# A change to a kernel

A Trainium2 kernel in raw Bass. Each change is traced through the code before it is run; then its result is given, and at the end why.

## The inputs

From the reference program:

~~~python
D_MODEL = 1024
BATCH = 1
SEQ = 256
DEPTH = 1
HEAD_DIM = 64
RWKV_HEADS = 6
RWKV_W = RWKV_HEADS * HEAD_DIM
D_DECAY_LORA = 64
D_AAA_LORA = 64
D_GATE_LORA = 128
RWKV_SPLITS = (RWKV_W, RWKV_W, RWKV_W, D_DECAY_LORA, D_AAA_LORA, D_GATE_LORA)
RWKV_COLS = sum(RWKV_SPLITS)
GN_EPS = 64e-5
NSA_Q_HEADS = 6
NSA_KV_GROUPS = 2
NSA_Q_PER_KV = NSA_Q_HEADS // NSA_KV_GROUPS
NSA_W = NSA_Q_HEADS * HEAD_DIM
NSA_KV_W = NSA_KV_GROUPS * HEAD_DIM
NSA_N_BRANCH = 3
NSA_SPLITS = (NSA_W,) + (NSA_KV_W,) * 6 + (NSA_Q_HEADS * NSA_N_BRANCH,)
NSA_COLS = sum(NSA_SPLITS)
CMP_LEN = 32
CMP_STRIDE = 16
CMP_HIDDEN = 128
SEL_LEN = 64
SEL_TOPK = 16
WINDOW = 512
Q_BLOCK = 64
FORCED_BONUS = 1e3
NEG_INF = -1e30
S5_GROUPS = 16
S5_CH = 16
S5_W = S5_GROUPS * S5_CH
S5_STATE = 64
DT_MIN = 0.001
DT_MAX = 0.1
D_MIX = RWKV_W + NSA_W + S5_W
N_IN = RWKV_COLS + NSA_COLS + S5_W
D_FF = 2816
CONV_W = 3
PLE_DIM = 256
NORM_EPS = 1e-6
DEPTH_2 = 2
N_POOL_LAYERS = DEPTH_2 // 2
ATTN_BLOCK = 128
def setup_inputs(seed=0):
    out = dict(first_inputs(seed))
    for name, value in second_inputs(seed + 1).items():
        if name != "x":
            out[name + "_2"] = value
    return out
def setup_inputs(seed=0):
    import zlib
    import numpy as np
    out = dict(_drawn_inputs(seed))
    spreads = {}
    factors = {'post_mix_norm': 3.738,
     'pre_ffn_norm': 3.498,
     'post_ffn_norm': 4.765,
     'rw_k_k': 7.73,
     'rw_k_a': 4.228,
     'rw_gn_w': 4.828,
     'rw_gn_b': 4.522,
     'cmp_pe_k': 64.0,
     'cmp_pe_v': 8.0,
     's5_lam_re': 64.0,
     's5_lam_im': 25.6,
     's5_log_dt': 26.544,
     's5_b_re': 36.896,
     's5_b_im': 35.752,
     's5_c_re': 36.808,
     's5_c_im': 36.28,
     'conv_b': 3.578,
     'ple_norm': 8.0,
     'ada_b_2': 3.27,
     'norm1_g_2': 7.089,
     'norm2_g_2': 4.892,
     'pool_scale_2': 3.654,
     'kv_norm_g_2': 8.0,
     'kv_ada_b_2': 8.0,
     'ffn_conv_b_2': 8.0}
    for name, (base, spread) in spreads.items():
        noise = np.random.default_rng([zlib.crc32(name.encode()), seed]).standard_normal(out[name].shape)
        drawn = base * np.exp(spread * noise) if base else spread * noise
        out[name] = __import__('jax').numpy.asarray(drawn.astype(out[name].dtype))
    for name, factor in factors.items():
        out[name] = (out[name] * factor).astype(out[name].dtype)
    return out
~~~

## The kernel

This version passes the check below. Parts that the changes do not touch are left out, as marked.

~~~python
import itertools
import math
from contextlib import ExitStack
import concourse.bass as bass
from concourse import mybir
F32 = mybir.dt.float32
F32R = mybir.dt.float32r
ALU = mybir.AluOpType
ACT = mybir.ActivationFunctionType
AX = mybir.AxisListType
P = 128
T = 256
D = 1024
KT = D // P
FF = 2816
FT = FF // P
HD = 64
BANKS = 8
SLOTS = 6
SLOT = 2048
# ... lines 21 to 54 left out
def two_block_kernel(nc, a, out):
    ctx = ExitStack()
    with ctx:
# ... lines 58 to 86 left out
        block3 = sb("block3", 3)
        block2 = sb("block2", 2)
        row_ok = sb("row_ok", 2)
        par = sb("par", 6 * P + 8)
        dt_rows = sb("dt_rows", 2)
        dt_wide = sb("dt_wide", P)
        drv = sb("drv", 32)
        cond = sb("cond", KT)
        first_gain = sb("first_gain", KT)
        gain_rows = sb("gain_rows", P, KT)
        mod = sb("mod", 112)
        gsc = sb("gsc", 40)
        pT = shaped(sb("pT", 2 * T), 2, T)
        h = shaped(sb("h", KT * T), KT, T)
        rs = sb("rs", 16)
        gn_small = shaped(sb("gn_small", 24), 2, 3, 2, 2)
        HN, ARENA0, ARENA = SLOTS * SLOT, SLOTS * SLOT + 2 * KT * T, 27520
        def place(name, off, dtype, *dims):
            with ExitStack() as brief:
                if off:
                    brief.enter_context(nc.sbuf_tensor(name + "_offset", [P, off], F32))
                flat = brief.enter_context(nc.sbuf_tensor(name, [P, math.prod(dims)], dtype))
            return shaped(flat, *dims)
# ... lines 110 to 117 stand in the diff
            n = math.prod(dims)
            assert off + n <= ARENA, (off, dims)
            flat = arena[:, off:off + n]
            return flat if len(dims) == 1 else shaped(flat, *dims)
        def parts(name, off, *dims):
            assert off + math.prod(dims) <= ARENA
            return place(name, ARENA0 + off, F32R, *dims)
        banks = ctx.enter_context(nc.psum_tensor("banks", [P, BANKS, 512], F32))
        xtok = at(0, 2, D)
        stage = at(2048, 6, P)
        ptok = at(2816, 2, T)
        zs = at(0, RW_TILES, T)
        kcs = at(2816, 4, T)
        kd = at(3840, 4, T)
        qT = at(4864, 3, T)
        vtok = at(5632, 2, T)
        gate = at(6144, 2, 18)
        uT = at(6208, 2, T)
        lora_w = at(6720, 384)
        g2_w = at(7104, 384)
        cw2 = at(7488, 3, HD)
        M0 = 7680
        tabC, tabS = at(M0, 8, T), at(M0 + 2048, 8, T)
# ... lines 141 to 158 left out
        otok = at(M0 + 14480, 2, 384)
        chid = at(NB, P)
        hid = at(NB + 768, 2, 32)
        kcT = at(NB + 896, 2, NCMP)
        vbd = at(NB + 928, 2, 3, HD)
        csc = at(NB + 1312, 2, 6, 32)
        cst = at(NB + 1696, 2, 4, 6)
        nst = at(NB + 1744, 4, 4, 2)
        cpt = (at(M0 + 14032, 2, P), at(NB + P, 2, P))
        hidv = at(M0 + 14288, 2, 3, 32)
        W = [at(M0 + 768 * i, 3, T) for i in range(12)]
        TM = [[at(M0 + 768 * i, 2, 3, P) for i in range(6)] + [at(M0 + 15360 + 768 * i, 2, 3, P) for i in range(3)],
              [at(o, 2, 3, P) for o in (2816, 3584, 4352, 5664, 6432, M0 + 17664, M0 + 18432)] +
              [place("hn_a", HN, F32, 2, 3, P), place("hn_b", HN + KT * T, F32, 2, 3, P)]]
        KEEP = [[at(M0 + 12288 + 768 * i, 2, 3, P) for i in range(4)],
                [TM[0][4], TM[0][5], TM[1][7], at(768, 2, 3, P)]]
        tok4 = [at(M0 + 9216, 4, 3, P), at(5664, 4, 3, P)]
        AM = [at(M0 + 10752, 3, 2, P), place("am_1", HN + KT * T, F32, 3, 2, P)]
        AU = [at(M0 + 11520, 3, 2, P), at(1536, 3, 2, P)]
        EB, HB = at(M0, 4, 3, P), at(M0 + 1536, 4, 3, P)
        ST = at(2816, 7, 3, P)
        Pend = at(5632, 3, 8)
        assert M0 + 17664 <= ARENA
# ... lines 182 to 189 stand in the diff
        assert 13312 + FT * T <= HI0
        ct = at(5632, 2, 2, T)
        eT = at(8192, KT, T)
        eb, sqb, yb = at(6656, KT, T), at(8704, KT, T), at(10752, KT, T)
        pu = at(10240, KT, T)
        pv = at(12288, 2, D)
        dk, dv, dq = at(0, 2, 6, T), at(3072, 2, 2, 3, T), at(6144, 2, 6, T)
        late_sums = at(0, 512)
        dsc = [shaped(late[:, 6 * T:9 * T], 2, 3 * P), at(9216, 2, 6 * P)]
        dpt = [(at(18808, 3, P), shaped(late[:, 9 * T:9 * T + 3 * P], 3, P)), (at(10752, 6, P), at(11520, 6, P))]
        attn = at(12288, KT, T)
        dst = at(14336, 4, 3, 2)
        hn2 = at(14400, KT, T)
        hn2_lo, hn2_hi = parts("hn2_lo", 14400, KT, T), parts("hn2_hi", 16448, KT, T)
        assert 18496 + 39 * KT <= 18808 and 18808 + 3 * P <= HI0
        late_pad = at(18496, KT, 39)
        outt = at(0, 2, D)
        dint = at(12288, 2, T)
        wide_sb = at(12800, T)
        def rows(x, pat, **k):
            return x.rearrange(pat, **k)
        vecs = [("pre_mix", rows(a["pre_mix_norm"], "l (j p) -> (l j) p", p=P)),
                ("post_mix", rows(a["post_mix_norm"], "l (j p) -> (l j) p", p=P)),
# ... lines 213 to 256 left out
        def kmaj(w, c0, c1, k0=0, k1=KT):
            return w.rearrange("(k p) n -> p k n", p=P)[:, k0:k1, c0:c1]
# ... lines 259 to 293 left out
        for f in range(3):
# ... lines 295 to 298 left out
            for m in range(4):
                for i in range(3):
                    chunk_src["down", f, m, i] = k256(ffn_down[f], m, 8 * i, min(8 * i + 8, FT))
# ... lines 302 to 320 left out
        psum_ready = sem("psum_ready")
# ... lines 322 to 334 left out
        def given_back(job):
# ... lines 336 to 347 left out
            if job[0] == "uu" and job[1] > 0:
                return sem("act_split"), FT * job[1] + job[2] + 1
# ... lines 350 to 356 left out
        def half_no(x, f, j):
            return 2 * (FT - 2) * (f - 1) + 4 * (j // 2 - 1) + 2 * x + j % 2 + 1
# ... lines 359 to 375 left out
        conv_base = [0, 2 * FT, 3 * FT]
# ... lines 377 to 387 left out
        def _(pe):
# ... lines 389 to 458 left out
                    n, m = src.shape[0], src.shape[1]
                    last = nc.tensor.transpose(b[0:m, off:off + n], src, ident[0:n, 0:n])
                    off += n
                close(last)
            def tile(job, key, c0, rhs, part=0, kts=KT, m=P, first=None, n=T):
                b = opened(job)
                w = chunk(key)[part]
                for k in range(kts):
                    if first:
                        first(k)
                    l = w[:, k, c0:c0 + m]
                    last = mm(b[0:m, 0:n], l, rhs[:, k, :], start=(k == 0), stop=(k == kts - 1))
                close(last)
            def three_passes(o, w, x, start, stop):
                (w_lo, w_hi), (x_lo, x_hi) = w, x
                mm(o, w_hi, x_hi, start=start, stop=False)
                mm(o, w_hi, x_lo, start=False, stop=False)
                return mm(o, w_lo, x_hi, start=False, stop=stop)
            def two_passes(b, w, pair, high, start, stop):
                w_lo, w_hi = w
                mm(b, w_hi, pair, start=start, stop=False, skip_group_check=True)
                return mm(b[:, T:2 * T], w_lo, high, start=False, stop=stop, skip_group_check=True)
            def paired_tile(job, key, c0):
# ... lines 482 to 488 stand in the diff
                b = opened(job)
                w = chunk(key)
                for k in range(KT):
                    last = three_passes(b[0:m, 0:T], [v[:, k, c0:c0 + m] for v in w], [v[:, k, :] for v in x],
                                        k == 0, k == KT - 1)
                close(last)
            def split_rows(job, outs, key, x):
                b = opened(job)
                w = chunk(key)
                for cols_, cut in outs:
                    for k in range(KT):
                        last = three_passes(b[:, cols_], [v[:, k, cut] for v in x], [v[:, k, :] for v in w],
                                            k == 0, k == KT - 1)
                close(last)
            def steadied(o, n):
                for _ in range(n):
                    mm(o[:, 0:T], steady[:, :], steady[:, :].unsqueeze(1).broadcast_to([P, 2, P]))
            def first_tiles(rnd, jobs, x, ks=tuple(range(KT)), ms=None, norm=None, idle=0):
                low, high = x
                todo = []
                if norm is not None:
                    b_ms = opened(("ms", norm[0]))
                for job, key, c0 in jobs:
                    b = opened(job)[:, 0:T]
                    todo.append((b, [v[:, :, c0:c0 + P] for v in chunk(key)]))
                steadied(todo[0][0], idle)
                for n, k in enumerate(ks):
                    pe.wait_ge(sem("x_high"), KT * (rnd + 1) + n + 1)
                    for b, (w_lo, w_hi) in todo:
                        mm(b, w_hi[:, k, :], high[:, k, :], start=(n == 0), stop=False)
                        mm(b, w_lo[:, k, :], high[:, k, :], start=False, stop=False)
                for t, (b, (_, w_hi)) in enumerate(todo):
                    for n, k in enumerate(ks):
                        if t == 0:
                            pe.wait_ge(sem("x_split"), KT * (rnd + 1) + n + 1)
                        if t == 0 and n == KT - 1 and norm is not None:
                            mean_square_of(norm[0], b_ms, norm[1], (0,))
                        if t == len(todo) - 1 and n == KT - 1 and ms is not None:
                            gathered(ms)
                        last = mm(b, w_hi[:, k, :], low[:, k, :], start=False, stop=(n == KT - 1))
                    close(last, 2 if ms is not None and t == len(todo) - 1 else 1)
# ... lines 530 to 556 left out
            def projection(rnd, name, key, x, ms=None, ks=tuple(range(KT)), idle=0):
                tiles = [((name, m), (key, m // 2), 128 * (m % 2)) for m in range(8)]
                first_tiles(rnd, tiles[:4], x, ks, ms[0] if ms else None, idle=idle)
                for t in tiles[4:7]:
                    split_tile(*t, x)
                if ms is None:
                    split_tile(*tiles[7], x)
                    return
                last_tile(tiles[7][0], tiles[7][1], x, ms)
# ... lines 566 to 583 left out
            def ada(n=1):
                for _ in range(n):
                    if ada_left:
# ... lines 587 to 589 left out
                        first, final = i == group[0], i == group[-1]
                        if first:
# ... lines 592 to 596 left out
                        for k in range(KT):
# ... lines 598 to 602 left out
                            last = mm(banks[q:q + 32, ADA_BANK, :], x, w[:, k % 4, :],
                                      start=(first and k < 4), stop=(final and k >= 4), tile_position=(0, q),
# ... lines 605 to 628 left out
            xz = (hn_lo, hn_hi)
            zt = [(("rw", i) if i < 11 else ("q", i - 11), ("in", i // 2), 128 * (i % 2)) for i in range(14)]
            todo = []
            for job, key, c0 in zt[:2]:
                b = opened(job)[:, 0:T]
                todo.append((b, [v[:, :, c0:c0 + P] for v in chunk(key)]))
            for k in range(KT):
                pe.wait_ge(sem("x_high"), k + 1)
                for b, (_, w_hi) in todo:
                    mm(b, w_hi[:, k, :], hn_hi[:, k, :], start=(k == 0), stop=False)
            for k in range(KT):
                pe.wait_ge(sem("x_split"), k + 1)
                for b, (_, w_hi) in todo:
                    mm(b, w_hi[:, k, :], hn_lo[:, k, :], start=False, stop=False)
# ... lines 643 to 717 left out
            def compressed_scores():
# ... lines 719 to 721 left out
                for s in range(2):
                    halves = [opened(("cs", s, x)) for x in range(2)]
                    for i in range(3):
                        for x, b in enumerate(halves):
# ... lines 726 to 832 left out
            def gram(name, s):
                lw, rw = {"N": (7, 6), "L": (6, 7), "MT": (8, 6), "Rb": (7, 9), "Rk": (8, 9)}[name]
                cut = slice(s * P, s * P + P)
                halves = [(opened((name, s, p)), slice(64 * p, 64 * p + 64)) for p in range(2)]
                for c in range(3):
                    for b, q in halves:
# ... lines 839 to 999 left out
            for c, b in enumerate(gw_banks):
                for s in range(2):
                    for p in range(2):
                        last = mm(b[p * HD:p * HD + HD, s * P:s * P + P],
                                  gn_small[:, 1, c, s, p:p + 1].broadcast_to([P, HD]), ident[:, :])
                close(last)
            def spread_kept(i):
                kept = [held_back() for _ in range(4)]
                for x in range(3):
                    numbered(("xs", i, x), kept[x])
                numbered(("wd", i), kept[3])
                pe.wait_ge(sem("rs_small"), NORM_ORDER.index(i) + 1)
                for s in range(2):
                    last = mm(banks[:, kept[3], s * P:s * P + P], rs_of(i)[:, 2 + s:3 + s].broadcast_to([P, P]), ident[:, :])
                close(last, 4)
                return kept
            projection(0, "out", "out", (hn_lo, hn_hi), (1, sqb), (3, 4, 5, 6, 7, 0, 1, 2))
            ple(2)
            kept = spread_kept(1)
            down_used = [0]
            def last_turn(s, k):
                pe.wait_ge(sem("h_gained"), k + 1)
                o = P * (k % 4)
# ... lines 1023 to 1032 stand in the diff
                    turn_of[0] = kept[0]
                    spread(2, False)
                    ada_columns()
                for t in tiles[begin:]:
                    if f:
                        paired_tile(*t)
                    else:
                        split_tile(*t, (hn_lo, hn_hi))
                for m in range(4):
                    if f == 0 and m == 2:
                        b = opened(("ms", 4))
                        pe.wait_ge(sem("eb_sum"), 1)
                        for s in range(2):
                            last = mm(b[:, s:s + 1], hn[:, 0, s * P:s * P + P], ones_mean[:, 0:1], start=(s == 0),
                                      skip_group_check=True)
                        close(last)
                    if f == 0 and m == 3:
                        spread(4, False)
                    if m == 0:
                        gathered(ms[0])
                    outs = [opened(("down", f, 2 * m + i)) for i in range(2)]
                    if m == 3:
                        current_job = current[0]
                        b_ms = opened(("ms", ms[0]))
                        current[0] = current_job
                    for c in range(3):
                        key = ("down", f, m, c)
                        w = chunk(key)
                        n = chunk_src[key][0].shape[1]
                        for i in range(2):
                            for k in range(n):
                                t = 8 * c + k
                                if m == 0 and i == 0:
# ... lines 1066 to 1072 stand in the diff
                                                        t == 0, t == FT - 1)
                            if c == 2:
                                close(last, 2 if m == i == 0 else 1)
                        if f == 2 and (m, c) == (3, 1):
                            current_job = current[0]
                            for x in range(2):
                                for s in range(2):
                                    last_banks[s, x] = opened(("fin", s, x))
                            current[0] = current_job
                            for k in (0, 1, 2, 4, 5):
                                for s in range(2):
                                    last_turn(s, k)
                        if c < 2:
                            last.then_inc(sem("down_used"), 1)
                            down_used[0] += 1
                            chunk_used[key] = (sem("down_used"), down_used[0])
                            used_at[key] = job_no["down", f, 2 * m] - 0.5
                if f < 2:
                    mean_square_of(ms[0], b_ms, ms[1], (0, 6, 7))
                    spread(ms[0])
                else:
                    mean_square_of(ms[0], b_ms, ms[1], (0, 6))
                    for s in range(2):
                        last_turn(s, 6)
# ... lines 1097 to 1102 left out
            ffn(0, 1, (3, sqb))
            projection(2, "pg", "pleg", (hn_lo, hn_hi), (5, sqb), idle=13)
# ... lines 1105 to 1125 left out
            tiles = [(("pi", m), ("pin", m // 2), 128 * (m % 2)) for m in range(8)]
            first_tiles(3, tiles[:4], (hn_lo, hn_hi), idle=9)
            split_tile(*tiles[4], (hn_lo, hn_hi))
            pe.wait_ge(sem("bands_ready"), 1)
            grouped(0)
            split_tile(*tiles[5], (hn_lo, hn_hi))
            grouped(1)
            pooled(0)
            split_tile(*tiles[6], (hn_lo, hn_hi))
            pooled(1)
            grouped(2)
            split_tile(*tiles[7], (hn_lo, hn_hi))
# ... lines 1138 to 1142 left out
            def keys(c, br, i):
                key, off = (("kv", 4 * br), 128 * i) if c == 0 else (("kv", 4 * br + c, i), 0)
                split_tile(("dk", c, br, i), key, off, (hn_lo, hn_hi))
# ... lines 1146 to 1148 left out
            def values(c, br, s):
                b = opened(("dv", c, br, s))
                w = chunk(("kv", 12 + 4 * br + c))
                for k in range(KT):
                    last = three_passes(b[:, 0:T], [v[:, k, s * P:s * P + P] for v in (hn_lo, hn_hi)],
# ... lines 1154 to 1215 left out
            first_tiles(6, [(("dk", 0, br, i), ("kv", 4 * br), 128 * i) for br in range(2) for i in range(2)],
                        (hn_lo, hn_hi), idle=8)
# ... lines 1218 to 1228 left out
            def out_passes(m, bank, ks):
                w = chunk(("do", m // 2))
                cut = slice(128 * (m % 2), 128 * (m % 2) + 128)
                for k in ks:
                    last = three_passes(banks[:, bank, 0:T], [v[:, k, cut] for v in w], (hn_lo[:, k, :], hn_hi[:, k, :]),
# ... lines 1234 to 1237 left out
                pe.wait_ge(sem("x_high"), KT * 9 + 6)
# ... lines 1239 to 1262 left out
            pe.wait_ge(sem("x_high"), KT * 10)
# ... lines 1264 to 1268 left out
            split_tile(("dw", 6), ("do", 3), 0, (hn_lo, hn_hi))
            last_tile(("dw", 7), ("do", 3), (hn_lo, hn_hi), (8, hn2))
# ... lines 1271 to 1325 left out
        def _(pool):
# ... lines 1327 to 1448 left out
            def attention_low(ks):
                for k in ks:
                    pool.wait_ge(sem("x_high"), KT * 9 + k + 1)
                    led.emit(g.tensor_tensor(hn_lo[:, k, :], attn[:, k, :], hn_hi[:, k, :].bitcast(F32), ALU.subtract),
# ... lines 1453 to 1456 left out
            for k in range(1, KT):
                pool.wait_ge(sem("squares"), square_base[2] + k + 1)
                led.emit(g.tensor_tensor(sqb[:, 0, :], sqb[:, 0, :], sqb[:, k, :], ALU.add),
# ... lines 1460 to 1463 left out
            for n, (l, sc, gn) in enumerate(((0, 1, cols("norm1", 8)), (0, 4, cols("norm2", 8)), (2, 1, cols("kv_norm", 8)),
                                             (1, 1, cols("norm1", 8, 8)))):
                c0 = 48 * l + 8 * sc
                led.emit(g.tensor_scalar(gsc[:, 8 * n:8 * n + 8], mod[:, c0:c0 + 8], 1.0, None, ALU.add))
# ... lines 1468 to 1479 left out
        def _(dve):
# ... lines 1481 to 1520 left out
                dve.wait_ge(sem("x_high"), KT + n + 1)
# ... lines 1522 to 1557 left out
                        dve.wait_ge(sem("x_high"), KT * (rnd + 1) + k + 1)
# ... lines 1559 to 1579 left out
            scaled_parts(0, lambda k: first_gain[:, k:k + 1], -1, hn_hi, hn_lo, sem("x_scaled"),
# ... lines 1581 to 1887 left out
            for k in range(3, 8):
                low_part(k - 3, hn_lo[:, k, :], hn[:, k, :], hn_hi[:, k, :])
# ... lines 1890 to 1947 left out
                stt(gw[c], gw[c], col("gn_b", c), W[11][:, c, :], ADD, ADD)
            settle()
            for c in range(3):
                tt(gw[c], gw[c], W[10][:, c, :], MUL, sem("mix_rw"))
            for c in range(3):
                low_part(5 + c, hn_lo[:, c, :], gw[c], hn_hi[:, c, :])
            def add_normed_split(i, gain, y, rnd, high, low, next_gain=None):
                wide, x = norm_scale(i)
                scaled = []
                for k in range(KT + 2):
                    if k < KT:
                        if k >= 3:
                            dve.wait_ge(sem("x_split"), KT * (rnd + 1) + k - 2)
                        stt(x[k % 3], y[:, k, :], col(gain, k), wide, MUL, MUL)
                        scaled.append(led.count["dve_own"])
                    if 1 <= k <= KT:
                        own_done(scaled[k - 1])
                        tt(x[(k - 1) % 3], h[:, k - 1, :], x[(k - 1) % 3], ADD, sem("h_ready"))
                    if k >= 2:
                        dve.wait_ge(sem("h_copied"), KT * (rnd - 1) + k - 1)
                        if next_gain is None:
                            tt(low[:, k - 2, :], x[(k - 2) % 3], high[:, k - 2, :].bitcast(F32), SUB, sem("x_split"))
                        else:
# ... lines 1971 to 1976 stand in the diff
                    return bank_of(("ug", f, j))[:, T:2 * T] if f == 0 else bank_of(("uu", f, j))[:, 0:T]
                def joined(x, j):
                    b = take((("ug", "uu")[x], f, j))
                    dve.wait_ge(sem("half_copied"), half_no(x, f, j))
                    tt(b[:, 0:T], b[:, T:2 * T], ct[:, j % 2, 1, :], ADD, sem("half_joined"))
                def product(j):
                    u = j % 2
                    if f and j > 1:
                        joined(1, j)
                        settle()
                    dve.wait_ge(sem("gate_act"), FT * f + j + 1)
                    if f:
                        take(("uu", f, j))
                    else:
                        placed(("uu", f, j))
                    other, y = ct[:, u, 1 if f == 0 else 0, :], in_psum(j)
                    tt(act_hi[:, j, :], other, y, MUL)
                    tt(y, other, y, MUL, sem("act_ready"))
                def act_low(j):
                    dve.wait_ge(sem("act_ready"), FT * f + j + 1)
                    tt(act_lo[:, j, :], in_psum(j), act_hi[:, j, :].bitcast(F32), SUB, sem("act_split"))
                def convolved(x, j, between=None):
                    nm = ("ug", "uu")[x]
# ... lines 2000 to 2018 left out
                for j in range(0, FT, 2):
# ... lines 2020 to 2031 left out
                act_low(FT - 1)
# ... lines 2033 to 2041 left out
            def modulated(i, n, rnd, low, high, shift, **k):
                return scaled_parts(i, lambda k: gsc[:, 8 * n + k:8 * n + k + 1], rnd, high, low, sem("x_scaled"), shift, **k)
            for k in range(1, 6):
                add_square(1, k, sqb)
            add_normed_split(1, "post_mix", yb, 1, hn_hi, hn_lo, "pre_ffn")
# ... lines 2047 to 2068 left out
            for k in range(1, 6):
                add_square(3, k, sqb)
            add_normed_split(3, "post_ffn", yb, 2, hn_hi, hn_lo)
# ... lines 2072 to 2074 left out
            for m in range(KT + 1):
# ... lines 2076 to 2083 left out
                    stt(h[:, m - 1, :], g, 0.5, h[:, m - 1, :], MUL, ADD, sem("h_ready"))
                if m >= 4:
                    add_square(5, m - 3, sqb)
            dve.wait_ge(sem("gains"), 4)
            modulated(5, 0, 3, hn_lo, hn_hi, 0)
            def grouped(gq):
                b = take(("pv", gq, 1))
                copy(pv[:, 1, gq * T:gq * T + T], b[:, 0:T], *freed(("pv", gq, 1)))
            def pooled(m):
                dve.wait_ge(sem("pp_scaled"), m + 1)
                low_part(32 + m, eT_lo[:, m, :], bank_of(("pp", m))[:, T:2 * T], eT_hi[:, m, :])
            grouped(0)
            grouped(1)
            for m in range(4):
                pooled(m)
            grouped(2)
            pooled(4)
            pooled(5)
            grouped(3)
            pooled(6)
            pooled(7)
            for m in range(8):
                b = take(("po", m))
                stt(h[:, m, :], b[:, 0:T], mc(0, 2, m), h[:, m, :], MUL, ADD, *freed(("po", m)))
# ... lines 2108 to 2114 stand in the diff
            dve.wait_ge(sem("x_split"), KT * 8)
            modulated(7, 3, 7, hn2_lo, hn2_hi, 48, slots=(wide, second_slots))
            slopes48 = dilated_slopes(48)
            def dil_bias(i):
                hp, s = i // 2, i % 2
                nk = P * (s + 1)
                if i >= 2:
                    dve.wait_ge(psum_ready, job_no["dp", i - 2, 1, s] + 1)
                for job, brs in (("da", (0, 1)), ("db", (2,))) if s else (("da", (0, 1, 2)),):
                    for x in range(2):
                        b = take((job, i, x))
                        for n, br in enumerate(brs):
                            stt(dsc[s][:, x, br * nk:br * nk + nk], bdist[:, br, s, 0:nk],
                                -float(slopes48[16 * br + 2 * hp + x]), b[:, n * nk:n * nk + nk], MUL, ADD,
                                *(freed((job, i, x)) if br == brs[-1] else (None, None)))
                settle()
                led.emit(v.tensor_reduce(dst[:, i % 4, 0, :], dsc[s], AX.X, ALU.max, negate=True), sem("dil_max"))
            def dil_inverse(i):
                s = i % 2
                dve.wait_ge(sem("dil_probs"), 2 * i + 2)
                rec(dst[:, i % 4, 2, :], dst[:, i % 4, 1, :], sem("dil_rec"))
            def dil_parts(i):
                if i % 2:
# ... lines 2138 to 2145 left out
                y = attn[:, i // 2, s * P:s * P + P]
                copy(y, b[:, P:2 * P])
                settle()
                tt(y, b[:, 0:P], y, MUL, *freed(("dy", i)))
            led.emit(v.memset(late_pad, 0.0))
            settle()
            ts(late_pad[:, :, 7], cond[:, :], 0.5, MUL, signal=sem("pad_ready"))
            dil_bias(0)
            dil_inverse(0)
            for i in range(16):
                if i < 15:
                    dil_bias(i + 1)
                if i > 0:
                    dil_out(i - 1)
                dil_parts(i)
                if i < 15:
                    dil_inverse(i + 1)
            dil_out(15)
            for m in (6, 7):
                low_part(64 + m, hn_lo[:, m, :], attn[:, m, :], hn_hi[:, m, :])
            for m in range(8):
                b = take(("dw", m))
                stt(h[:, m, :], b[:, 0:T], mc(1, 2, m), h[:, m, :], MUL, ADD, *freed(("dw", m)))
# ... lines 2169 to 2175 stand in the diff
            rec(rs_of(9)[:, 2:4], rs_of(9)[:, 0:2], sem("rs_small"))
            settle()
            for x in range(2):
                b = take(("fin", 0, x))
                ts(outt[:, 0, 512 * x:512 * x + 512], b, rs_of(9)[:, 2:3], MUL, signal=freed(("fin", 0, x))[0],
                   value=freed(("fin", 0, x))[1])
        @block.scalar
        def _(act_):
            led = Ledger(act_, sem("act_own"))
            take0 = taker(act_)
            sum_jobs = [("adas", False), ("adas", True)]
            settle = led.settle
            def af(o, x, func=ACT.Identity, signal=None, value=None, **k):
                led.emit(nc.scalar.activation(o, x, func, **k), signal, value)
            def sums_before(job):
                while sum_jobs and job_no[sum_jobs[0]] < job_no[job]:
                    aj = sum_jobs.pop(0)
                    af(late_sums if aj[1] else sums, take0(aj), ACT.Identity, *freed(aj))
            split_order = sorted(split_no, key=split_no.get)
            chunk_order = sorted(chunk_no, key=chunk_no.get)
            high_done = [0]
            def reach(job, limit=99):
                sums_before(job)
# ... lines 2199 to 2225 left out
                af(x_hi, x, ACT.Identity, sem("x_high"), **k)
# ... lines 2227 to 2415 left out
            def ple(m):
                b = take0(("pl", m))
                af(eb[:, m, :], b[:, 0:T], ACT.Identity, *freed(("pl", m)))
            for c in range(3):
                af(zs[:, 3 + c, :], take0(("gm", c))[:, 0:T], ACT.Square, sem("gn_sq"))
            for c in range(3):
                af(zs[:, c, :], bank_of(("gm", c))[:, 0:T], ACT.Identity, *freed(("gm", c)))
            sqrt_table()
            b = take0(("gv",))
            af(gn_small[:, 0].rearrange("p a b c -> p (a b c)"), b[:, 0:12], ACT.Sqrt, *freed(("gv",)), bias=gn_eps_col)
            for m in (0, 1, 4, 5, 6, 7):
                ple(m)
            reach(("gw", 2), 1)
            for c in range(3):
                act_.wait_ge(sem("mix_rw"), c + 1)
                high_part(hn_hi[:, c, :], bank_of(("gw", c))[:, 0:T])
            def out_squares(i, jobs, y, k0=0):
                sqrt_table()
                for k, job in enumerate(jobs, k0):
                    b = take(job) if k < 7 else take0(job)
                    o = sqb[:, k, :] if k else take0(("acc", i))[:, 0:T]
                    af(o, b[:, 0:T], ACT.Square, sem("squares"))
                    af(y[:, k, :], b[:, 0:T], ACT.Identity, *freed(job))
# ... lines 2439 to 2444 stand in the diff
                    if f == 0:
                        if j or x:
                            reach((("ug", "uu")[x], f, j))
                        act_.wait_ge(sem("normed"), 4 * (j // 2) + 2 * x + j % 2 + 1)
                        b = bank_of((("ug", "uu")[x], f, j))
                    else:
                        b = take(("ug", f, j))
                        if j > 1:
                            act_.wait_ge(sem("half_joined"), half_no(x, f, j))
                    if j >= 2:
                        act_.wait_ge(sem("act_ready" if x or f else "gate_act"), FT * f + j - 1)
                    w, bc = W0 + 2 * n + 22 * x + j, B0 + 22 * x + j
                    af(ct[:, j % 2, x, :], b[:, 0:T], ACT.Identity, sem("conv_own"), scale=par[:, w:w + 1],
                       bias=par[:, bc:bc + 1])
                def gated(j):
                    if f or j:
                        reach(("uu", f, j))
                    t = ct[:, j % 2, 0, :]
                    if f == 0:
                        act_.wait_ge(sem("conv_done"), j + 1)
                        af(bank_of(("ug", f, j))[:, T:2 * T], t, ACT.Gelu_apprx_tanh, sem("gate_act"))
                    else:
                        act_.wait_ge(*freed(("ug", f, j)))
# ... lines 2468 to 2473 left out
                for j in range(0, FT, 2):
# ... lines 2475 to 2497 left out
            for k in range(KT):
# ... lines 2499 to 2502 left out
                af(sqb[:, k, :], x[k % 3], ACT.Square, sem("squares"))
# ... lines 2504 to 2510 left out
            act_.wait_ge(psum_ready, job_no["uu", 0, FT - 1] + 1)
# ... lines 2512 to 2522 left out
            def gate_square(k):
                act_.wait_ge(sem("h_ready"), 2 * KT + k + 1)
                o = sqb[:, k, :] if k else take0(("acc", 5))[:, 0:T]
# ... lines 2526 to 2535 left out
            modulate(5, 1, hn_hi, 0)
# ... lines 2537 to 2539 left out
            def grouped(gq):
                b = take(("pv", gq, 0))
                af(pv[:, 0, gq * T:gq * T + T], b[:, 0:T], ACT.Identity, *freed(("pv", gq, 0)))
            def pooled(m):
                b = take(("pp", m))
                high_part(eT_hi[:, m, :], b[:, 0:T], scale=col("pool_scale", m))
                af(b[:, T:2 * T], b[:, 0:T], ACT.Identity, sem("pp_scaled"), scale=col("pool_scale", m))
            for m in range(5):
                pool_in(m)
            grouped(0)
            pool_in(5)
            grouped(1)
            for m in (0, 1):
                pooled(m)
            pool_in(6)
            for m in (2, 3):
                pooled(m)
            grouped(2)
            pool_in(7)
            for m in (4, 5):
                pooled(m)
            grouped(3)
            for m in (6, 7):
# ... lines 2563 to 2569 stand in the diff
            modulate(7, 3, hn_hi, 96)
            reach(("dk", 0, 0, 0))
            modulate(7, 4, hn2_hi, 48, second_slots)
            def keys_out(c, br, i):
                b = take(("dk", c, br, i))
                af(dk[:, c % 2, 2 * br + i, :], b[:, 0:T], ACT.Identity, *freed(("dk", c, br, i)))
            def values_out(c, br, s):
                b = take(("dv", c, br, s))
                af(dv[:, c % 2, s, br, :], b[:, 0:T], ACT.Identity, *freed(("dv", c, br, s)))
            def queries_out(c, br, i):
                b = take0(("dq", c, br, i)) if (c, i) == (3, 1) else take(("dq", c, br, i))
                af(dq[:, c % 2, 2 * br + i, :], b[:, 0:T], ACT.Identity, *freed(("dq", c, br, i)), scale=0.125)
            def projected(c):
                for br in range(3):
                    yield keys_out(c, br, 0)
                for br in range(3):
                    yield queries_out(c, br, 0)
                for br in range(3):
                    for s in range(2):
                        yield values_out(c, br, s)
                for br in range(3):
                    yield keys_out(c, br, 1)
                for br in range(3):
                    yield queries_out(c, br, 1)
# ... lines 2594 to 2612 left out
                    for s in range(2):
                        act_.wait_ge(*freed(("dy", 2 * k + s)))
                    high_part(hn_hi[:, k, :], attn[:, k, :])
            dil_exp(0)
            for _ in range(FIRST_SHARE):
                next(coming, None)
            for i in range(16):
                if i >= 2:
                    act_.wait_ge(psum_ready, job_no["dy", i - 2] + 1)
                for x in range(2):
                    b = take(("dp", i, x, 0)) if 0 < i < 12 else take0(("dp", i, x, 0))
                    af(dpt[i % 2][x][:, 0:3, :], shaped(b[:, 0:384], 3, P), ACT.Identity, *freed(("dp", i, x, 0)))
                if i < 15:
                    dil_exp(i + 1)
                for _ in range(SHARES[i]):
                    next(coming, None)
                if i == 11:
                    attention_high(range(5))
                if i == 12:
                    reach(("dp", 12, 1, 0))
                    attention_high((5,))
                if 12 <= i < 15:
                    reach(("da", i + 2, 0) if i < 14 else ("dy", 14))
# ... lines 2636 to 2642 stand in the diff
                gone(("down", 2, k), 99 if k < 7 else 0)
                o = hn[:, k, :] if k else take0(("acc", 9))[:, 0:T]
                af(o, h[:, k, :], ACT.Square, sem("squares"))
                af(h_last[:, k, :], h[:, k, :], ACT.Identity, sem("h_gained"), scale=col("final", k))
            root(9)
            act_.wait_ge(sem("rs_small"), NORM_ORDER.index(9) + 1)
            for x in range(2):
                b = take0(("fin", 1, x))
                af(outt[:, 1, 512 * x:512 * x + 512], b, ACT.Identity, *freed(("fin", 1, x)), scale=rs_of(9)[:, 3:4])
_INS = ['x', 'p', 'pre_mix_norm', 'post_mix_norm', 'pre_ffn_norm', 'post_ffn_norm', 'w_in', 'w_out', 'shift_mu',
        'rw_w0', 'rw_w2', 'rw_a0', 'rw_a2', 'rw_g2', 'rw_k_k', 'rw_k_a', 'rw_r_k', 'rw_gn_w', 'rw_gn_b', 'cmp_pe_k',
        'cmp_pe_v', 'cmp_w1_k', 'cmp_w2_k', 'cmp_w1_v', 'cmp_w2_v', 's5_lam_re', 's5_lam_im', 's5_log_dt', 's5_b_re',
        's5_b_im', 's5_c_re', 's5_c_im', 's5_d', 's5_w_glu', 'w_up', 'conv_w', 'conv_b', 'w_down', 'w_ple', 'ple_norm',
        'w_ple_gate', 'c_2', 'ada_w_2', 'ada_b_2', 'norm1_g_2', 'norm2_g_2', 'pool_w_in_2', 'pool_w_grp_2',
        'pool_scale_2', 'pool_w_out_2', 'kv_norm_g_2', 'kv_ada_w_2', 'kv_ada_b_2', 'w_kv_2', 'attn_w_q_2',
        'attn_w_o_2', 'ffn_w_up_2', 'ffn_conv_w_2', 'ffn_conv_b_2', 'ffn_w_down_2', 'final_g_2']
def kernel(**inputs):
    import numpy as _np
    import concourse.bacc as _bacc
    from concourse import mybir as _mybir
    from concourse.bass_utils import run_bass_kernel_spmd as _run
    nc = _bacc.Bacc("TRN2", target_bir_lowering=False, num_devices=1)
    arrays, args = {}, {}
# ... lines 2666 to 2673 left out
~~~

## The check

Each version is built for the chip and then run in the instruction-level simulator with its race detector on. The run must end, and the outputs must be finite and agree with the reference within bounds. A version can fail by a data race, a semaphore race, a deadlock, NaN or inf, wrong values, a read of memory that it has not written, or a refusal by the build. The simulator fills memory that was never written with NaN and refuses most reads of bytes that still belong to an earlier tile. The race detector takes semaphore waits and drains, with what follows from them, as order. Queue order serves between TensorE's matmuls and transposes, except in the row-tile case below; on another engine it does not order a compute instruction's write after an earlier compute instruction's read, whatever the distance. It also counts as data races, when nothing orders them, two engines on one PSUM bank and 32-partition quadrant, reads included; two matmuls from different row tiles of one tiling mode into one bank and quadrant; and two Pool instructions in which different Q7 cores both read or both write the same 16 partitions, the cores being counted from each operand's start partition. A wait on an engine's compute instruction covers its earlier compute instructions. Most reads of SBUF or PSUM bytes last written under another tensor's name are refused, padding included.

## Change 1, to the kernel above

~~~diff
--- before.py
+++ after.py
@@ -110,8 +110,10 @@
         ring = place("ring", 0, F32, SLOTS, SLOT)
         ring_lo = place("ring_lo", 0, F32R, SLOTS, SLOT)
         hn = place("hn", HN, F32, KT, T)
-        hn_pair = place("hn_pair", HN, F32R, 2, KT, T)
-        hn_lo, hn_hi = hn_pair[:, 0], hn_pair[:, 1]
+        hn_lo = place("hn_lo", HN, F32R, KT, T)
+        hn_hi = place("hn_hi", HN + KT * T, F32R, KT, T)
+        hn_pair = place("hn_pair", HN, F32R, KT, 2, T)
+        up_lo, up_hi = hn_pair[:, :, 0, :], hn_pair[:, :, 1, :]
         h_last = place("h_last", HN + KT * T, F32, KT, T)
         arena = place("arena", ARENA0, F32, 1, ARENA)[:, 0, :]
         def at(off, *dims):
@@ -182,8 +184,9 @@
         HI0 = ARENA - HI_SLOTS * SLOT
         ring_hi = parts("ring_hi", HI0, HI_SLOTS, SLOT)
         act = at(0, FT, T)
-        act_pair = parts("act_pair", 0, 2, 13312)[:, :, 0:FT * T].rearrange("p a (t n) -> p a t n", n=T)
-        act_lo, act_hi = act_pair[:, 0], act_pair[:, 1]
+        act_pair = parts("act_pair", 6656, FT, 2, T)
+        act_parts = [(parts("act_lo", 0, FT, T), parts("act_hi", 13312, FT, T))] + \
+            [(act_pair[:, :, 0, :], act_pair[:, :, 1, :])] * 2
         early_pair = parts("early_hi", M0 + 6144, 2, SLOT)
         early_hi = [early_pair[:, 0, :], early_pair[:, 1, :], parts("early_third", M0 + 17664, 1, SLOT)[:, 0, :]]
         eT_lo, eT_hi = parts("eT_lo", 8192, KT, T), parts("eT_hi", 0, KT, T)
@@ -482,7 +485,7 @@
                 b = opened(job)
                 w = chunk(key)
                 for k in range(KT):
-                    last = two_passes(b, [v[:, k, c0:c0 + P] for v in w], hn_pair[:, :, k, :], hn_hi[:, k, :],
+                    last = two_passes(b, [v[:, k, c0:c0 + P] for v in w], hn_pair[:, k, :, :], up_hi[:, k, :],
                                       k == 0, k == KT - 1)
                 close(last)
             def split_tile(job, key, c0, x, m=P):
@@ -1023,10 +1026,11 @@
                 return nc.tensor.transpose(last_banks[s, k // 4][:, o:o + P], h_last[:, k, s * P:s * P + P], ident[:, :])
             last_banks = {}
             def ffn(f, first, ms):
+                act_lo, act_hi = act_parts[f]
                 tiles = [((nm, f, 2 * i + x), (nm, f, i), 128 * x) for i in range(FT // 2) for nm in ("ug", "uu")
                          for x in range(2)]
                 begin = 4 if f else 3
-                first_tiles(first, tiles[:begin], (hn_lo, hn_hi), norm=None if f else (2, sqb), idle=8 if f else 0)
+                first_tiles(first, tiles[:begin], (up_lo, up_hi) if f else (hn_lo, hn_hi), norm=None if f else (2, sqb), idle=8 if f else 0)
                 if f == 0:
                     for bank in kept:
                         held.remove(bank)
@@ -1066,7 +1070,7 @@
                                     pe.wait_ge(sem("act_split"), FT * f + t + 1)
                                 halves = [v[:, k, i * P:i * P + P] for v in w]
                                 if f and 2 * m + i < 7:
-                                    last = two_passes(outs[i], halves, act_pair[:, :, t, :], act_hi[:, t, :],
+                                    last = two_passes(outs[i], halves, act_pair[:, t, :, :], act_hi[:, t, :],
                                                       t == 0, t == FT - 1)
                                 else:
                                     last = three_passes(outs[i][:, 0:T], halves, (act_lo[:, t, :], act_hi[:, t, :]),
@@ -1971,6 +1975,7 @@
                             stt(low[:, k - 2, :], x[(k - 2) % 3], col(next_gain, k - 2), high[:, k - 2, :].bitcast(F32),
                                 MUL, SUB, sem("x_split"))
             def ffn(f):
+                act_lo, act_hi = act_parts[f]
                 W0, B0, n = (row0["conv_w"], row0["conv_b"], 44) if f == 0 else \
                     (row0["fconv_w"] + 66 * (f - 1), row0["fconv_b"] + 22 * (f - 1), 22)
                 def in_psum(j):
@@ -2108,7 +2113,7 @@
                 if 2 <= m <= 6:
                     add_square(6, m - 1, hn)
             settle()
-            modulated(6, 1, 5, hn_lo, hn_hi, 24)
+            modulated(6, 1, 5, up_lo, up_hi, 24)
             ffn(1)
             settle()
             wide, _ = modulated(7, 2, 6, hn_lo, hn_hi, 96)
@@ -2169,7 +2174,7 @@
                 for k in {5: (1, 2, 3, 4), 6: (5,)}.get(m, ()):
                     add_square(8, k, hn2)
             settle()
-            modulated(8, 4, 9, hn_lo, hn_hi, 72)
+            modulated(8, 4, 9, up_lo, up_hi, 72)
             ffn(2)
             settle()
             placed(("ms", 9))
@@ -2439,6 +2444,7 @@
             def modulate(i, n, high, sh, slots=None):
                 high_parts(i, n, high, lambda k: mod[:, sh + k:sh + k + 1], slots)
             def ffn(f):
+                act_lo, act_hi = act_parts[f]
                 W0, B0, n = (row0["conv_w"], row0["conv_b"], 44) if f == 0 else \
                     (row0["fconv_w"] + 66 * (f - 1), row0["fconv_b"] + 22 * (f - 1), 22)
                 def own(x, j):
@@ -2563,7 +2569,7 @@
                 pooled(m)
             summed_squares(6, hn, lambda k: gone(("po", k), 99 if k < 7 else 0))
             root(6)
-            modulate(6, 2, hn_hi, 24)
+            modulate(6, 2, up_hi, 24)
             ffn(1)
             summed_squares(7, hn, lambda k: gone(("down", 1, k), 99 if k < 7 else 0))
             root(7)
@@ -2636,7 +2642,7 @@
             attention_high((6, 7))
             summed_squares(8, hn2, lambda k: gone(("dw", k), 99 if k < 7 else 0))
             root(8)
-            modulate(8, 5, hn_hi, 72)
+            modulate(8, 5, up_hi, 72)
             ffn(2)
             sqrt_table()
             for k in range(KT):
~~~

### Trace

1. The hunks in order.
 - `hn_lo`, `hn_hi` become own F32R tensors at HN and HN + 2048. `hn_pair` becomes (KT, 2, T) at HN, with views `up_lo`, `up_hi`.
 - `act_pair` moves to arena word 6656 as (FT, 2, T). `act_parts[0]` is the pair at 0 and 13312; `act_parts[1]` and `[2]` are the interleaved views.
 - `paired_tile` reads `hn_pair[:, k, :, :]` and `up_hi[:, k, :]`.
 - PE `ffn` picks `act_parts[f]`, and `first_tiles` gets the `up_` views when f is 1 or 2.
 - The down pass reads `act_pair[:, t, :, :]`.
 - DVE `ffn` picks its parts; `modulated(6...)` and `modulated(8...)` write `up_lo` and read `up_hi`.
 - ACT `ffn` picks its parts; `modulate(6...)` and `modulate(8...)` write `up_hi`.
 No semaphore, count or bank changes.

2. Footprints. KT * 2 * T = 8 * 512 = 4096 words, so `hn_pair` fills HN to ARENA0 exactly. `act_pair` has 22 * 512 = 11264 words: 6656 to 17920. The old high half ended at 13312 + 5632 = 18944, which `assert 13312 + FT * T <= HI0` bounds, so the new end lies below `ring_hi`. `ct` is `at(5632, 2, 2, T)`, ending at 5632 + 1024 = 6656, exactly where `act_pair` starts. `late_pad` starts at 18496, above 17920. No overlap with buffers printed as live in `ffn(1)` or `ffn(2)`.

3. Does the wide product still land in the right halves? `two_passes` runs `mm(b, w_hi, pair...)`, then `w_lo` times high into `b[:, T:2 * T]`. The old pair slice `[:, :, k, :]` had shape (P, 2, T) with low first. The new `hn_pair[:, k, :, :]` has the same shape, is contiguous over 512 elements, and puts low at index 0. The columns 0:T get w_hi*low and T:2T get w_hi*high + w_lo*high. For `act_pair[:, t, :, :]`, t = 0 covers 6656 to 7168, t = 11 covers 12288 to 12800, t = 21 covers 17408 to 17920. The output is still 512 fp32, one bank. Dtype stays F32R, so each operand is as legal as before.

4. Names. Which tensor writes the bytes that each f = 1 read takes? `modulate(6, 2, up_hi, 24)` writes high through `hn_pair`; `modulated(6, 1, 5, up_lo, up_hi, 24)` reads high and writes low through the same tensor. `first_tiles(... (up_lo, up_hi) if f ...)` and `paired_tile` read it. For f = 2 the pair is `modulated(8, ...up_lo, up_hi, 72)` and `modulate(8, 5, up_hi, 72)`. For f = 0 `add_normed_split(1, ..., hn_hi, hn_lo, "pre_ffn")` uses the separate names and `split_tile(*t, (hn_lo, hn_hi))` reads them. Round 6 writes `hn_lo`, `hn_hi` afresh before the keys read those. All consistent.

5. The act names: DVE `product` and `act_low` write `act_hi[:, j, :]`, `act_lo[:, j, :]` from `act_parts[f]`. For f above 0 these are `act_pair` views, and PE reads `act_pair`, or the same views for the eighth tile (2m + i = 7). For f = 0 the separate tensors serve both sides, because `if f and ...` keeps the pair path off. A closed suspicion.

6. The squares. `hn` occupies HN to HN + 2048, once entirely under `hn_lo`; now `up_hi[0]` sits on `hn[:, 1, :]`, up to `up_hi[3]` on `hn[:, 7, :]`. Can ACT write `up_hi` while PE or DVE still reads squares of norm 6? The scaled value that ACT converts needs norm 6's scale, which needs the mean-square matmuls over `hn`, whose sums include DVE's `add_square(6, ...)`. DVE's `scaled_parts` signals `x_scaled` only after `norm_scale(6)`. The bodies of `norm_scale` and `high_parts` are left out, but the value dependence puts every square read before the first high part. Each later `up_lo` write follows its high part.

7. Norm 8 uses `hn2` for squares, so the question is the earlier content. `out_passes` and the "dw" tiles read old `hn_lo` and `hn_hi`; new `up_hi[0]` at HN + 256 covers `hn_lo[1]`. `last_tile(("dw", 7), ..., (8, hn2))` gathers norm 8 after the square of `dw` 7, itself after the last "dw" matmuls. Pool's `attention_low` and DVE's `low_part(64 + m, ...)` reads of `hn_hi` feed those matmuls through their signals. Thus all readers finish before ACT writes.

8. After the FFN: `summed_squares(7, hn, lambda k: gone(("down", 1, k)...))` writes `hn` over `up` bytes. Every up matmul is issued before the down jobs on PE, and the Trainium skill's TensorE page says matmuls complete in program order. A closed down bank therefore covers all reads of `hn_pair`. At the end, `h_last` (HN + 2048) and `hn[:, k, :]` are written after `gone(("down", 2, k), ...)`, so the same line closes it.

9. New arena bytes at f = 1: `act_hi[0]` at 6912 and `act_lo[6]` at 9728 fall on `eT_lo` (8192 to 10240); higher tiles fall on `pu` and `pv`. Readers are the grouped, pooled and "po" matmuls. `product(0)` waits `gate_act`, which needs up tiles that need norm 6, which needs the `po` results. DVE's own earlier reads are followed by `x_split` that PE awaits, so its write has a semaphore path even without a `settle()` between `modulated` and `ffn(1)`.

10. At f = 2 the range covers part of `dq` (6144 to 9216), `dsc[1]`, the `dpt` pair at 10752, `attn`, `dst`, `hn2` and part of `hn2_hi`. All feed attention or norm 8, complete before round 9's high parts. Between the FFNs, `dq` is written by ACT after `dk`, `dq` matmuls issued after `down`; TensorE completion order covers the `act_pair` reads. `outt` at 0 no longer overlaps the act bytes of f = 2.

11. Remaining: `dint = at(12288, 2, T)` and `wide_sb = at(12800, T)` (to 13056) lay in the old hole 6656 to 13312 and now lie under tiles t = 11 and 12. Is either alive during `ffn(1)` or `ffn(2)`? Their users are left out. Both also lie under `pv` and `attn`, so they cannot hold values across those stages; a temporary built during `ffn(1)` or `ffn(2)` alone could race. Nothing printed shows such a use. Likewise, no printed line uses the removed outer `act_lo`, `act_hi`.

12. Weighing. The riskiest new access is ACT's write of `up_hi` over the `hn` squares of norm 6, closed by the dependence of `x_scaled` on `norm_scale(6)`. The arena move is closed by `product`'s wait on `gate_act`, except for the unseen users of step 11. Views, names and shapes agree on all three engines. No failure follows from the printed lines; the forecast is a pass, with a data race through a hidden temporary as the main remainder.

Verdict before the run: it passes the check (chance of passing: 80 in 100).

### Result

The version passed the check. It also gave the right result on a Trainium2 chip.

## Why change 1 passed

A near version failed with a data race:

~~~text
RaceCondition: Single-core race (core 0)
READ(hn) without proper synchronization with prior op WRITE(hn_pair) which is Activation instruction #145, but this READ is only synchronized with Activation instructions through #144.
Prior Instruction I-15254 : ACT Activation wait:S[psum_ready]>=122 out=[dt.float32r@hn_pair_set+1792:[[4096, 128], [1, 256]]] in=[dt.float32@banks_set+2048:[[4096, 128], [1, 256]], 0, 1, 0] func=ActivationFunctionType.Identity  update:S[x_high]++1
[cut]
~~~

From that version to this one:

~~~diff
--- before.py
+++ after.py
@@ -111,6 +111,8 @@
         ring_lo = place("ring_lo", 0, F32R, SLOTS, SLOT)
         hn = place("hn", HN, F32, KT, T)
+        hn_lo = place("hn_lo", HN, F32R, KT, T)
+        hn_hi = place("hn_hi", HN + KT * T, F32R, KT, T)
         hn_pair = place("hn_pair", HN, F32R, KT, 2, T)
-        hn_lo, hn_hi = hn_pair[:, :, 0, :], hn_pair[:, :, 1, :]
+        up_lo, up_hi = hn_pair[:, :, 0, :], hn_pair[:, :, 1, :]
         h_last = place("h_last", HN + KT * T, F32, KT, T)
         arena = place("arena", ARENA0, F32, 1, ARENA)[:, 0, :]
@@ -484,5 +486,5 @@
                 w = chunk(key)
                 for k in range(KT):
-                    last = two_passes(b, [v[:, k, c0:c0 + P] for v in w], hn_pair[:, k, :, :], hn_hi[:, k, :],
+                    last = two_passes(b, [v[:, k, c0:c0 + P] for v in w], hn_pair[:, k, :, :], up_hi[:, k, :],
                                       k == 0, k == KT - 1)
                 close(last)
@@ -1029,5 +1031,5 @@
                          for x in range(2)]
                 begin = 4 if f else 3
-                first_tiles(first, tiles[:begin], (hn_lo, hn_hi), norm=None if f else (2, sqb), idle=8 if f else 0)
+                first_tiles(first, tiles[:begin], (up_lo, up_hi) if f else (hn_lo, hn_hi), norm=None if f else (2, sqb), idle=8 if f else 0)
                 if f == 0:
                     for bank in kept:
@@ -2112,5 +2114,5 @@
                     add_square(6, m - 1, hn)
             settle()
-            modulated(6, 1, 5, hn_lo, hn_hi, 24)
+            modulated(6, 1, 5, up_lo, up_hi, 24)
             ffn(1)
             settle()
@@ -2173,5 +2175,5 @@
                     add_square(8, k, hn2)
             settle()
-            modulated(8, 4, 9, hn_lo, hn_hi, 72)
+            modulated(8, 4, 9, up_lo, up_hi, 72)
             ffn(2)
             settle()
@@ -2568,5 +2570,5 @@
             summed_squares(6, hn, lambda k: gone(("po", k), 99 if k < 7 else 0))
             root(6)
-            modulate(6, 2, hn_hi, 24)
+            modulate(6, 2, up_hi, 24)
             ffn(1)
             summed_squares(7, hn, lambda k: gone(("down", 1, k), 99 if k < 7 else 0))
@@ -2641,5 +2643,5 @@
             summed_squares(8, hn2, lambda k: gone(("dw", k), 99 if k < 7 else 0))
             root(8)
-            modulate(8, 5, hn_hi, 72)
+            modulate(8, 5, up_hi, 72)
             ffn(2)
             sqrt_table()
~~~

The easiest place to break was any stage where `hn` is still read while high parts are written. `hn` covers words HN to HN + 2048. With `hn_hi = place("hn_hi", HN + KT * T, ...)` no high part written through `hn_hi` touches it, and `hn_lo[:, k, :]` covers exactly `hn[:, k, :]`. This keeps `low_part(k - 3, hn_lo[:, k, :], hn[:, k, :], hn_hi[:, k, :])` for k = 3 to 7 right.

The near version interleaved `hn_lo` and `hn_hi` everywhere. Its message shows ACT writing `hn_pair` at +1792 = 3 * 512 + 256, the high half of k = 3, from PSUM. The same words are `hn[:, 7, :]`, since 7 * 256 = 1792. In the passing version `hn_hi[:, 3, :]` starts at HN + 2816. The reader is cut off; likely it is ACT's own read of `hn[:, 7, :]` in the first block. The rule is the message's: a read of `hn` needs order with the `hn_pair` write, and it was ordered only through Activation #144, not #145.

The interleaved views now serve only `ffn(1)` and `ffn(2)`. For norm 6 the scale depends on the squares in `hn` before `up_hi` is written; norm 8 keeps its squares in `hn2`.

The trace in hindsight. The forecast was right. Step 4 came nearest to the deciding fact: it kept the separate names for f = 0. It checked names only, and no step asked whether a high part could cover a live `hn` in the first block, where the near version likely failed. Step 6 worked out the right overlap, `up_hi[3]` on `hn[:, 7, :]`, but only for norm 6.

Step 9 is false in "`act_hi[0]` at 6912 ... fall on `eT_lo` (8192 to 10240)": that tile covers 6912 to 7168, and the first tile on `eT_lo` is t = 3, starting at 8192.

Step 6 rested partly on the left-out bodies of `norm_scale` and `high_parts`, step 11 on the unseen users of `dint` and `wide_sb`. The pass settles both doubts for the checker.

To carry over. When a low/high pair is interleaved over a buffer that also has a plain view, compute which plain tile each high part now covers, in every stage that uses the pair, and find the order between its readers and that write.
